# A change to a kernel

A Trainium2 kernel in raw Bass. Each change is traced through the code before it is run; then its result is given, and at the end why.

## The inputs

From the reference program:

~~~python
D_MODEL = 1024
BATCH = 1
SEQ = 256
DEPTH = 1
POOL_WIDTH = D_MODEL // 2
POOL_WINDOWS = (2, 4, 8, 16)
N_POOL_GROUPS = len(POOL_WINDOWS)
POOL_GROUP = POOL_WIDTH // N_POOL_GROUPS
N_HEADS = 8
HEAD_DIM = 64
ATTN_WIDTH = N_HEADS * HEAD_DIM
MOBA_BLOCK = 256
MOBA_TOPK = 3
Q_CHUNK = 32
D_FF = 4 * D_MODEL
N_BRANCHES = 2
IN_WIDTH = POOL_WIDTH + 3 * ATTN_WIDTH + N_BRANCHES * D_MODEL
EPS = 1e-6
NEG = -1e30
DEPTH_2 = 2
MIX_WIDTH = D_MODEL
CONV_WIDTH = MIX_WIDTH // 2
ATT_WIDTH = MIX_WIDTH - CONV_WIDTH
N_ATT_HEADS = ATT_WIDTH // HEAD_DIM
N_CONV_GROUPS = CONV_WIDTH // HEAD_DIM
CONV_K = 3
N_MEM = 256
N_XHEADS = 4
XHEAD_DIM = D_MODEL // N_XHEADS
D_FF_2 = 2816
Q_BLOCK = 128
IN_COLS = 3 * CONV_WIDTH + 3 * ATT_WIDTH + N_ATT_HEADS
SPLITS = [CONV_WIDTH, 2 * CONV_WIDTH, 3 * CONV_WIDTH,
          3 * CONV_WIDTH + ATT_WIDTH, 3 * CONV_WIDTH + 2 * ATT_WIDTH,
          3 * CONV_WIDTH + 3 * ATT_WIDTH]
_drawn_inputs = setup_inputs
def setup_inputs(seed=0):
    out = dict(first_inputs(seed))
    for name, value in second_inputs(seed + 1).items():
        if name != "x":
            out[name + "_2"] = value
    return out
def setup_inputs(seed=0):
    import zlib
    import numpy as np
    out = dict(_drawn_inputs(seed))
    spreads = {}
    factors = {'b_gate': 8.0,
     'pool_scale': 2.986,
     'norm_mix_post': 2.843,
     'norm_mlp_pre': 3.272,
     'norm_mlp_post': 3.352,
     'g_xattn_2': 7.108,
     'g_mem_2': 4.807}
    for name, (base, spread) in spreads.items():
        noise = np.random.default_rng([zlib.crc32(name.encode()), seed]).standard_normal(out[name].shape)
        drawn = base * np.exp(spread * noise) if base else spread * noise
        out[name] = __import__('jax').numpy.asarray(drawn.astype(out[name].dtype))
    for name, factor in factors.items():
        out[name] = (out[name] * factor).astype(out[name].dtype)
    return out
~~~

## The kernel

This version passes the check below. Parts that the changes do not touch are left out, as marked.

~~~python
from contextlib import ExitStack
import numpy as np
import concourse.bass as bass
from concourse import mybir
F32 = mybir.dt.float32
F32R = mybir.dt.float32r
ALU = mybir.AluOpType
ACT = mybir.ActivationFunctionType
AX = mybir.AxisListType
P = 128
D = 1024
S = 256
TOK = S // P
KT = D // P
BT = KT // 2
HEADS, DH = 8, 64
PAIRS = HEADS // 2
XH, XDH = 4, 256
# ... lines 19 to 25 left out
TRI = 3 * P
# ... lines 27 to 39 left out
B1_PE = ["pool_mean", "pool_mix", "Tq", "Tk", "S0", "PT0", "PV0", "S1", "PT1", "PV1", "S2", "PT2",
         "PV2", "S3", "PT3", "PV3", "To"]
B1_ACT = ["p", "q", "ypT_hi", "qT", "v", "exp0", "exp1", "exp2", "exp3",
          "sig0", "sig1", "sig2", "sig3", "oT_hi"]
# ... lines 44 to 58 stand in the diff
        assert len(set(names)) == len(names), names
    def upto(self, name, layer=0):
        return layer * len(self.names) + self.names.index(name) + 1
    def one(self, name):
        assert self.names[self.at] == name, (self.names[self.at], name)
        self.at += 1
        return 1
    def closed(self):
        assert self.at == len(self.names), self.names[self.at:]
def program(nc, x, mem, stream, cols, consts, sel, poolmat, poolw, gate_bias, post_gain, final_gain, out):
    with ExitStack() as ctx:
        def sb(name, shape, dt=F32):
            return ctx.enter_context(nc.sbuf_tensor(name, shape, dt))
# ... lines 72 to 81 left out
        ident = cst[:, 0:P]
# ... lines 83 to 88 left out
        colsA = sb("colsA", [P, C_B1 + LAYERS * L_COLS])
        colsL = sb("colsL", [P, L_COLS])
        gfin = sb("gfin", [P, D])
        scratch = sb("scratch", [P, D])
# ... lines 93 to 98 stand in the diff
        lf = sb("lf", [P, 4, TOK, HEADS])
        nlf = sb("nlf", [P, TOK, P])
        cT = sb("cT", [P, S], F32R)
        qk_tok = sb("qk_tok", [P, 2, TOK, 512])
# ... lines 103 to 106 left out
        cu = sb("cu", [P, 2, TOK, 512])
        zb_tok = sb("zb_tok", [P, TOK, 512])
        uT = sb("uT", [P, 4, 2 + S])
        accT = sb("accT", [P, 4, S])
        kTx = sb("kTx", [P, KT, S])
# ... lines 112 to 121 stand in the diff
        gates = [None] * 4
        gates[0] = kTx[:, 0:4, :].rearrange("p k n -> p (k n)").rearrange("p (t n) -> p t n", t=TOK)
        gates[1] = kTx[:, 4:8, :].rearrange("p k n -> p (k n)").rearrange("p (t n) -> p t n", t=TOK)
# ... lines 125 to 139 left out
        ps = ctx.enter_context(nc.psum_tensor("ps", [P, 8, 512], F32))
# ... lines 141 to 152 left out
        rstd = sem("rstd")
# ... lines 154 to 160 left out
        inv_T, inv_ready = sem("inv_T"), sem("inv_ready")
        alibi_ready = sem("alibi_ready")
        b_pe, b_act, b_dve = Steps(sem("b_pe"), B1_PE), Steps(sem("b_act"), B1_ACT), Steps(sem("b_dve"), B1_DVE)
        l_pe, l_act, l_dve = Steps(sem("l_pe"), L_PE), Steps(sem("l_act"), L_ACT), Steps(sem("l_dve"), L_DVE)
        ST_X, ST_MEM, ST_WOUT, ST_NORM1, ST_MLP, ST_LAYER = range(6)
        ST_FFN1, ST_MIX, ST_ATT, ST_CONV, ST_XAT, ST_FFN2, NST = range(7)
        T_FFN, T_MEM, T_MIX, T_CONV, T_ATT, T_XAT = range(6)
        SQ_TILE = (0, 0, 4)
        PER_LAYER_RES, PER_LAYER_TURN, PER_LAYER_QUARTERS, PER_LAYER_SUMS = 16, 6 * BT, 15, 10
        def rstd_done(i):
            return 3 * i + 3
        def in_layer(l, i):
            return l * NST + (ST_LAYER + i)
        def rs(tile, t):
            return stat[:, tile, 4 + t:5 + t]
# ... lines 176 to 180 left out
            return l * PER_LAYER_QUARTERS + (12 + 3 * i + q + 1)
        def sums_of(l, i):
# ... lines 183 to 188 stand in the diff
        def landed(r3, c):
            return r3 * 16 + (c // RING + 1) * 16
# ... lines 191 to 220 left out
        def _(pe):
            def mm(bank_ap, lh, rh, start, stop):
                return nc.tensor.matmul(bank_ap, lh, rh, start=start, stop=stop)
            def wide(r3, c, part, banks, tiles=None):
                pe.wait_ge(unit_lo, upto_unit(r3, c))
                wh = w_hi[:, slot(c), :].rearrange("p (k n) -> p k n", k=4)
                wl = w_lo[:, slot(c), :].rearrange("p (k n) -> p k n", k=4)
                for k in range(4):
                    kk = 4 * part + k
                    if tiles is not None and kk % 2 == 0:
                        pe.wait_ge(turn_lo, tiles + kk // 2 + 1)
                    for t in range(TOK):
                        hi, lo = xT_hi[:, kk, t * P:(t + 1) * P], xT_lo[:, kk, t * P:(t + 1) * P]
                        mm(ps[:, banks[t], :], hi, wh[:, k, :], kk == 0, False)
                        mm(ps[:, banks[t], :], hi, wl[:, k, :], False, False)
                        last = mm(ps[:, banks[t], :], lo, wh[:, k, :], False, kk == 7)
                last.then_inc(unit_used, 1)
            def tall(r3, c, k0, base, start, stop, hi, lo, tiles=None, between=None):
# ... lines 239 to 243 left out
                if tiles is not None:
                    pe.wait_ge(turn_lo, tiles + k0 // 2 + 1)
# ... lines 246 to 272 left out
            def flipped(r3, c, part, banks, tiles=None, half_sem=None):
                pe.wait_ge(unit_lo, upto_unit(r3, c))
                wh = w_hi[:, slot(c), :].rearrange("p (k n) -> p k n", k=4)
                wl = w_lo[:, slot(c), :].rearrange("p (k n) -> p k n", k=4)
                def one(k, f):
                    kk, cs = 4 * part + k, slice(f * P, (f + 1) * P)
                    o = ps[:, banks[f // 2], (f % 2) * S:(f % 2) * S + S]
                    mm(o, wh[:, k, cs], xT_hi[:, kk, :], kk == 0 and f % 2 == 0, False)
                    mm(o, wh[:, k, cs], xT_lo[:, kk, :], False, False)
                    return mm(o, wl[:, k, cs], xT_hi[:, kk, :], False, kk == KT - 1 and f % 2 == 1)
                if part == 0:
                    for k in range(4):
                        if tiles is not None and k % 2 == 0:
                            pe.wait_ge(turn_lo, tiles + k // 2 + 1)
                        for f in range(4):
                            last = one(k, f)
                else:
                    if tiles is not None:
                        pe.wait_ge(turn_lo, tiles + BT)
# ... lines 292 to 304 stand in the diff
                    if wait is not None:
                        wait(k)
# ... lines 307 to 311 left out
            def turn_half(src, banks, k0):
                for k in range(4):
                    for t in range(TOK):
                        last = nc.tensor.transpose(ps[:, banks[k // 2], (k % 2) * S + t * P:(k % 2) * S + (t + 1) * P],
                                                   src[:, t, (k0 + k) * P:(k0 + k + 1) * P], ident)
                return last
# ... lines 318 to 332 left out
            def values(hp):
                for e in range(2):
                    h = 2 * hp + e
                    pt = PTb[:, 2 * (hp % 2) + e, :]
                    c0 = TRI + e * DH
# ... lines 338 to 341 left out
            A, B, N = (0, 1), (2, 3), (4, 5, 6, 7)
# ... lines 343 to 366 left out
            turn_half(q_tok, (6, 7), 0).then_inc(b_pe.sem, b_pe.one("Tq"))
            wide(0, 7, 1, B)
            pe.wait_ge(b_dve.sem, BB("k"))
            turn_half(k_tok, (4, 5), 0).then_inc(b_pe.sem, b_pe.one("Tk"))
            for i in range(8):
# ... lines 372 to 377 left out
                if i % 2 == 0:
# ... lines 379 to 381 left out
                    else:
                        pe.wait_ge(b_act.sem, b_act.upto("qT"))
                        pe.wait_ge(b_dve.sem, BB("kT"))
# ... lines 385 to 389 left out
            def values3():
                pe.wait_ge(b_dve.sem, BB("PT3"))
                values(3).then_inc(b_pe.sem, b_pe.one("PV3"))
            tall(0, 16, 0, 0, True, False, sT_hi, sT_lo, between=values3)
            pe.wait_ge(b_dve.sem, BB("O3"))
            turn_half(o_tok, (6, 7), 0).then_inc(b_pe.sem, b_pe.one("To"))
            tall(0, 17, 2, 0, False, True, sT_hi, sT_lo)
            pe.wait_ge(b_dve.sem, BB("oT_lo"))
# ... lines 398 to 410 left out
                tall(r3, c, tile, 4, start, False, sT_hi, sT_lo)
                tall(r3, c + 1, tile + 2, 4, False, stop, sT_hi, sT_lo)
# ... lines 413 to 418 stand in the diff
                for b in range(3):
                    c = c0 + 6 + 4 * b
                    up(r * 4, c, r * 3, b + 2, A)
                    down1(r * 4, c + 2, r * 3, b + 1, SQ_TILE[(b + 2) % 3])
            down1(0, c0 + 30, 0, 7, SQ_TILE[2], stop=True)
            with pe.Fori(0, LAYERS) as l:
                def ffn(which, base):
# ... lines 426 to 430 left out
                    tl = turns_before(l, 0 if which == 0 else 5)
# ... lines 432 to 449 left out
                def wait_act(n):
                    pe.wait_ge(l_act.sem, l_act.upto(n, l))
                def wait_dve(n):
                    pe.wait_ge(l_dve.sem, l_dve.upto(n, l))
                ffn(0, B1_UNITS)
                L3 = l * (LAYER // 3)
# ... lines 456 to 465 stand in the diff
                for k in range(KT):
                    for t in range(TOK):
                        hi, lo = xT_hi[:, k, t * P:(t + 1) * P], xT_lo[:, k, t * P:(t + 1) * P]
                        mm(ps[:, 4 + t, 0:HEADS], hi, fh[:, k, :], k == 0, False)
# ... lines 470 to 540 stand in the diff
                for t in range(TOK):
                    for k in range(4):
                        last = mm(ps[:, 0, 2 * t:2 * t + 2], ysq[:, k, t * P:(t + 1) * P], ones[:, 0:2], k == 0, k == 3)
# ... lines 544 to 550 stand in the diff
                wait_act("V1")
                tall(L3, m0 + 23, 4, 0, True, False, sT_hi, sT_lo)
# ... lines 553 to 572 stand in the diff
                                      kTx[:, 2 * h + k, :], k == 0, k == 1)
                    last.then_inc(l_pe.sem, l_pe.one(f"SX{h}"))
                for h in range(XH):
# ... lines 576 to 580 left out
                    last.then_inc(l_pe.sem, l_pe.one(f"PX{h}"))
                for half in range(2):
# ... lines 583 to 593 left out
                    last.then_inc(l_pe.sem, l_pe.one(f"OX{half}"))
# ... lines 595 to 597 left out
                turn(xq_tok, N, wait=o_wait)
                tl = turns_before(l, 4)
# ... lines 600 to 605 left out
        def _(act):
            copy, square, exp = ACT.Copy, ACT.Square, ACT.Exp
            def round_unit(r3, c):
# ... lines 609 to 611 left out
                nc.scalar.activation(w_hi[:, slot(c), :], raw[:, slot(c), :], copy).then_inc(unit_hi, 1)
            def turn_round(before, banks, gain):
                for b in range(BT):
# ... lines 615 to 617 left out
                    else:
                        for k in (2 * b, 2 * b + 1):
                            last = nc.scalar.activation(xT_hi[:, k, :], tiles_of(banks[b])[:, k % 2, :], copy,
                                                        scale=gain[:, k:k + 1])
                    last.then_inc(turn_hi, 1)
            def squares(src, tile, before):
                for t in range(TOK):
# ... lines 625 to 630 left out
                    nc.scalar.activation(out_, ap, square, accum_out=stat[:, tile, t:t + 1]).then_inc(sums, 1)
# ... lines 632 to 648 left out
            A, B, N = (0, 1), (2, 3), (4, 5, 6, 7)
            res_t = lambda t: res[:, t, :]
            def used(r3, c):
                act.wait_ge(unit_used, upto_unit(r3, c))
            def projected(banks, dst, tile):
                for t in range(TOK):
                    last = nc.scalar.activation(dst(t), ps[:, banks[t], :], copy, scale=rs(tile, t))
                return last
# ... lines 657 to 681 left out
            nc.scalar.activation(sel_r[:], sel_in, copy).then_inc(sel_ready, 1)
            round_unit(0, 3)
            used(0, 1)
            act.wait_ge(rstd, rstd_done(ST_X))
# ... lines 686 to 692 left out
            for g in range(4):
                last = nc.scalar.activation(sT_hi[:, g, :], ps[:, 4 + g // 2, (g % 2) * S:(g % 2) * S + S], copy,
                                            scale=colsA[:, C_PSCALE + g:C_PSCALE + g + 1])
# ... lines 696 to 698 left out
            wait_pe1("Tq")
# ... lines 700 to 712 left out
            wait_pe1("To")
# ... lines 714 to 725 left out
            c0 = B1_UNITS - B1_MLP
            round_unit(0, c0 + 2)
            squares(res_t, T_FFN, 8)
            def sq_round(jr, j, tile):
                act.wait_ge(sq_ready, jr + j + 1)
                nc.scalar.activation(sT_hi[:, tile:tile + 4, :], sq, copy).then_inc(sq_hi, 1)
# ... lines 732 to 754 left out
            with act.Fori(0, LAYERS) as l:
                L3 = l * (LAYER // 3)
                def wait_pe(n):
                    act.wait_ge(l_pe.sem, l_pe.upto(n, l))
                def wait_dve(n):
                    act.wait_ge(l_dve.sem, l_dve.upto(n, l))
                def did(ins, n):
                    ins.then_inc(l_act.sem, l_act.one(n))
                def ffn(which, base):
# ... lines 764 to 774 left out
                    def hid_round(jr, j, k0=0):
                        act.wait_ge(hid_ready, fb + jr + (f0 + j + 1))
                        nc.scalar.activation(sT_hi[:, k0:k0 + 2, :], hid, copy).then_inc(hid_hi, 1)
# ... lines 778 to 803 left out
                def unit(i):
                    round_unit(L3, m0 + i)
                turn_round(turns_before(l, 1), N, colsL[:, L_MIX:L_MIX + KT])
# ... lines 807 to 821 stand in the diff
                did(nc.scalar.activation(lf[:, 3], lf[:, 2], ACT.Ln, bias=1.0), "fln")
                unit(8)
                used(L3, m0 + 6)
                did(projected(A, lambda t: v_tok[:, t, :], T_MIX), "v")
                unit(9)
                wait_pe("cT")
# ... lines 828 to 834 stand in the diff
                unit(12)
                unit(13)
# ... lines 837 to 846 stand in the diff
                unit(15)
                unit(16)
                unit(17)
                wait_dve("soft3")
                did(probs(3), "exp3")
                unit(18)
                wait_dve("y")
                for c in range(4):
# ... lines 855 to 862 stand in the diff
                    last = nc.scalar.activation(sT_hi[:, 4 + c, :], ps[:, 4 + c // 2, (c % 2) * S:(c % 2) * S + S], copy,
                                                scale=colsL[:, L_ATT + c:L_ATT + c + 1])
                did(last, "oT_hi")
# ... lines 866 to 870 left out
                did(projected(B, lambda t: Vx[:, t, 512:1024], T_MEM), "V1")
                for i in range(23, 27):
                    unit(i)
                turn_round(turns_before(l, 3), N, colsL[:, L_XAT:L_XAT + KT])
# ... lines 875 to 895 stand in the diff
                    wait_pe(f"PX{h}")
                    did(nc.scalar.activation(PTb[:, h, :], ps[:, 4 + h, :], copy), f"PX{h}")
# ... lines 898 to 905 left out
        def _(dve):
            sub, mul, add, mx = ALU.subtract, ALU.mult, ALU.add, ALU.max
            stt = nc.vector.scalar_tensor_tensor
# ... lines 909 to 925 left out
            def used(r3, c):
                dve.wait_ge(unit_used, upto_unit(r3, c))
            def projected(banks, dst, tile):
# ... lines 929 to 936 stand in the diff
                    for t, (o0, nk) in enumerate(((0, P), (P, S))):
# ... lines 938 to 955 left out
            A, B, N = (0, 1), (2, 3), (4, 5, 6, 7)
# ... lines 957 to 979 left out
            wait_pe1("Tk")
            did1(nc.vector.tensor_copy(kT, two_banks(4)), "kT")
# ... lines 982 to 1003 left out
            wait_pe1("PV3")
            did1(values_out(3), "O3")
            wait_act1("oT_hi")
# ... lines 1007 to 1034 left out
            def post_norm(stat_i, gain, name, before):
# ... lines 1036 to 1041 left out
                dve.wait_ge(rstd, rstd_done(stat_i))
                wait_own1(name)
                for q in range(4):
                    half, t = divmod(q, TOK)
                    r = res[:, t, half * 512:half * 512 + 512]
                    stt(out=r, in0=Pb[:, q, :], scalar=rs(T_MIX, t), in1=r, op0=mul, op1=add).then_inc(res_ready, 1)
            post_norm(ST_WOUT, gpost[:, 0:D], "postmix", 4)
            turn_rest(2 * BT, N, colsA[:, C_MLPPRE:C_MLPPRE + KT])
# ... lines 1050 to 1060 stand in the diff
                for half in range(2):
                    if half == 0:
# ... lines 1063 to 1065 left out
                    stt(out=tiles2(relu[:, half, :]), in0=tiles_of(banks[half]), scalar=0.0, in1=inv_both, op0=mx,
                        op1=mul).then_inc(relu_ready, 1)
                dve.wait_ge(relu_ready, 2 * (jr + j + 1))
                r = relu.rearrange("p a (k n) -> p (a k) n", k=2)
                nc.vector.tensor_tensor(sq, r, r, mul).then_inc(sq_ready, 1)
            def sq_rest(jr, j, tile):
# ... lines 1072 to 1077 stand in the diff
            rest_unit(0, c0 + 5)
            squared(0, c0 + 3, 0, 1, B)
            rest_unit(0, c0 + 6)
# ... lines 1081 to 1098 left out
            with dve.Fori(0, LAYERS) as l:
                L3 = l * (LAYER // 3)
                def wait_pe(n):
                    dve.wait_ge(l_pe.sem, l_pe.upto(n, l))
                def wait_act(n):
                    dve.wait_ge(l_act.sem, l_act.upto(n, l))
                def wait_own(n):
                    dve.wait_ge(l_dve.sem, l_dve.upto(n, l))
                def did(ins, n):
                    ins.then_inc(l_dve.sem, l_dve.one(n))
                def onto_res(i, last_unit, base, scale):
                    for q in range(4):
# ... lines 1111 to 1116 left out
                        stt(out=r, in0=ps[:, base + q, :], scalar=scale(t), in1=r, op0=mul, op1=add).then_inc(res_ready, 1)
                def ffn(which, base):
# ... lines 1119 to 1122 left out
                    def hidden(r3, c, jr, j, banks):
                        n = fb + jr + (f0 + j + 1)
                        dve.wait_ge(gate_done, n)
                        nc.vector.tensor_tensor(gate_scaled, tiles_of(banks[0]), inv_both, mul).then_inc(gate_by_rms, 1)
                        used(r3, c)
                        nc.vector.tensor_tensor(up_scaled, tiles_of(banks[1]), inv_both, mul).then_inc(up_by_rms, 1)
# ... lines 1129 to 1132 left out
                        nc.vector.tensor_tensor(hid, up_scaled, gate_act, mul).then_inc(hid_ready, 1)
                    def hid_rest(jr, j, k0=0):
# ... lines 1135 to 1141 stand in the diff
                    rest_unit(L3, base + 5)
                    hidden(L3, base + 3, 0, 1, B)
# ... lines 1144 to 1161 left out
                def unit(i):
                    rest_unit(L3, m0 + i)
# ... lines 1164 to 1174 stand in the diff
                    last = stt(out=lf[:, 0, t, :], in0=ps[:, 4 + t, 0:HEADS], scalar=rs(T_MIX, t),
                               in1=colsL[:, L_BF:L_BF + HEADS], op0=mul, op1=add)
# ... lines 1177 to 1180 left out
                wait_act("fln")
                for c in (0, 32):
                    last = stt(out=nlf[:, :, c:c + HEADS], in0=lf[:, 0], scalar=0.0, in1=lf[:, 3], op0=ALU.min, op1=sub,
# ... lines 1184 to 1191 stand in the diff
                unit(10)
                def masked(hp):
                    return maxima(hp, lambda e: mask)
                wait_pe("S0")
# ... lines 1196 to 1198 left out
                wait_act("exp0")
                did(inverse_sums(0), "rinv0")
# ... lines 1201 to 1212 stand in the diff
                did(masked(1), "soft1")
                unit(13)
                wait_act("exp1")
                did(inverse_sums(1), "rinv1")
                wait_pe("PT1")
                did(probs_T(1), "PT1")
                unit(14)
                wait_own("rinv1")
                wait_pe("S2")
# ... lines 1222 to 1234 left out
                wait_act("exp2")
                did(inverse_sums(2), "rinv2")
# ... lines 1237 to 1252 stand in the diff
                did(inverse_sums(3), "rinv3")
                wait_pe("PT3")
                did(probs_T(3), "PT3")
# ... lines 1256 to 1263 stand in the diff
                for c in range(4):
                    last = rest(sT_lo[:, c, :], accT[:, c, :], sT_hi[:, c, :], colsL[:, L_CONV + c:L_CONV + c + 1])
                did(last, "ycT_lo")
# ... lines 1267 to 1272 stand in the diff
                    last = rest(sT_lo[:, 4 + c, :], two_banks(4)[:, c, :], sT_hi[:, 4 + c, :],
                                colsL[:, L_ATT + c:L_ATT + c + 1])
                did(last, "oT_lo")
# ... lines 1276 to 1286 stand in the diff
                unit(23)
                unit(24)
                dve.wait_ge(rstd, rstd_done(in_layer(l, ST_CONV)))
# ... lines 1290 to 1295 left out
                wait_own("resconv")
                unit(25)
                unit(26)
                onto_res(2, (L3, m0 + 24), 0, lambda t: rs(T_ATT, t))
# ... lines 1300 to 1316 stand in the diff
                for h in (1, 3):
                    wait_pe(f"PX{h}")
                    did(nc.vector.tensor_copy(PTb[:, h, :], ps[:, 4 + h, :]), f"PX{h}")
                wait_own("rinvx")
# ... lines 1321 to 1333 left out
            dve.wait_ge(rstd, rstd_done(ST_LAYER + LAYERS * NST))
            dve.wait_ge(gfin_in, 32)
            for t in range(TOK):
                stt(out=out_tok[:, t, :], in0=res[:, t, :], scalar=rs(T_XAT, t), in1=gfin[:], op0=mul,
                    op1=mul).then_inc(fin_ready, 1)
        @block.gpsimd
        def _(pool):
# ... lines 1341 to 1345 left out
            def statistic(i, tile, width):
                total, mean, inv = (stat[:, tile, 2 * i_:2 * i_ + 2] for i_ in range(3))
                nc.gpsimd.tensor_tensor(mean, total, consts2[:, 0 if width == D else 1, :], ALU.mult).then_inc(rstd, 1)
                pool.wait_ge(rstd, rstd_done(i) - 2)
                nc.gpsimd.tensor_tensor(mean, mean, consts2[:, 2, :], ALU.add).then_inc(rstd, 1)
                pool.wait_ge(rstd, rstd_done(i) - 1)
                nc.gpsimd.tensor_tensor(inv, mean, consts2[:, 3, :], ALU.pow).then_inc(rstd, 1)
# ... lines 1353 to 1366 left out
            for i, n_sums, tile in ((ST_WOUT, 8, T_MIX), (ST_NORM1, 10, T_FFN), (ST_MLP, 14, T_MIX)):
                pool.wait_ge(sums, n_sums)
                if i != ST_NORM1:
                    nc.gpsimd.tensor_tensor(stat[:, T_MIX, 0:2], part[:, 0:2], part[:, 2:4], ALU.add).then_inc(part_sum, 1)
# ... lines 1371 to 1373 left out
            with pool.Fori(0, LAYERS) as l:
                pool.wait_ge(turn_lo, turns_before(l, 0))
                nc.gpsimd.tensor_copy(colsL[:], colsA[:, bass.ds(l * L_COLS + C_B1, L_COLS)]).then_inc(cols_ready, 1)
                for i, (tile, n_sum, width) in enumerate((
                        (T_FFN, 0, D), (T_MIX, 1, D), (T_ATT, 2, 512), (T_CONV, None, 512), (T_XAT, 3, D), (T_FFN, 4, D))):
                    if n_sum is None:
                        pool.wait_ge(l_dve.sem, l_dve.upto("ssq", l))
# ... lines 1381 to 1475 left out
~~~

## The check

Each version is built for the chip and then run in the instruction-level simulator with its race detector on. The run must end, and the outputs must be finite and agree with the reference within bounds. A version can fail by a data race, a semaphore race, a deadlock, NaN or inf, wrong values, a read of memory that it has not written, or a refusal by the build. The simulator fills memory that was never written with NaN and refuses most reads of bytes that still belong to an earlier tile.

## Change 1, to the kernel above

~~~diff
--- before.py
+++ after.py
@@ -44,15 +44,14 @@
 B1_DVE = ["yT", "ypT_lo", "k", "kT", "soft0", "gate0", "rinv0", "PT0", "O0", "soft1", "gate1", "rinv1", "PT1",
           "O1", "soft2", "gate2", "rinv2", "PT2", "O2", "soft3", "gate3", "rinv3", "PT3", "O3", "oT_lo",
           "m1", "m2q0", "m2q1", "mh0", "m2q2", "m2q3", "mh1", "postmix", "postmlp"]
-L_PE = ["Tq", "Tk", "cT", "S0", "PT0", "PV0", "S1", "PT1", "Tu", "PV1", "S2", "PT2", "PV2", "S3", "PT3",
-        "Tzb", "PV3", "To", "TK0", "TK1", "ssq", "TX0", "TX1", "SX0", "SX1", "SX2", "SX3",
-        "PX0", "PX1", "PX2", "PX3", "OX0", "OX1"]
-L_ACT = ["q", "qT", "fexp", "fln", "v", "cT_hi", "zc", "exp0", "exp1", "uT", "zb", "exp2", "exp3", "yc_hi", "ysq", "K1",
-         "oT_hi", "V1", "xq0", "xqT0", "xq1", "xexp0", "xexp1", "xexp2", "xexp3", "PX0", "PX2"]
-L_DVE = ["k", "f", "fabs", "logf", "kT", "cT", "pad", "soft0", "rinv0", "PT0", "u", "O0", "soft1", "rinv1", "PT1",
-         "O1", "soft2", "rinv2", "PT2", "cv0", "K0", "O2", "soft3", "cv1", "rinv3", "PT3", "cv2", "y", "ycT_lo", "O3",
-         "oT_lo", "V0", "KT0", "KT1", "ssq", "resconv", "xq1", "xqT1", "xm0", "xneg0", "xm1", "xneg1", "xm2", "xneg2",
-         "xm3", "xneg3", "rinvx", "PX1", "PX3", "xo0", "xo1"]
+L_PE = ["cT", "S0", "PT0", "PV0", "S1", "PT1", "PV1", "S2", "PT2", "PV2", "S3", "PT3", "PV3", "To", "ssq",
+        "XQ2", "SX0", "SX1", "SX2", "SX3", "PX0", "PX1", "PX2", "PX3", "OX0", "OX1"]
+L_ACT = ["fexp", "fln", "v", "cT_hi", "zc", "exp0", "exp1", "zb", "exp2", "exp3", "yc_hi", "ysq",
+         "oT_hi", "V1", "xqT0", "xexp0", "xexp1", "xexp2", "xexp3", "PX0", "PX2"]
+L_DVE = ["inv_sq", "qT", "kT", "f", "fabs", "logf", "cT", "pad", "soft0", "rinv0", "PT0", "zcs", "u", "O0", "soft1",
+         "rinv1", "PT1", "O1", "soft2", "rinv2", "PT2", "cv0", "KT0", "O2", "soft3", "zbs", "cv1", "rinv3", "PT3",
+         "cv2", "y", "ycT_lo", "O3", "KT1", "oT_lo", "V0", "ssq", "resconv", "xqT1", "xqT2",
+         "xm0", "xneg0", "xm1", "xneg1", "xm2", "xneg2", "xm3", "xneg3", "rinvx", "PX1", "PX3", "xo0", "xo1"]
 class Steps:
     def __init__(self, sem, names):
         self.sem, self.names, self.at = sem, names, 0
@@ -93,6 +92,7 @@
         stat = sb("stat", [P, 6, 6])
         soft = sb("soft", [P, 2, 16])
         inv_row = sb("inv_row", [P, S])
+        inv_sq, inv_mem = sb("inv_sq", [P, S]), sb("inv_mem", [P, S])
         part = sb("part", [P, 4])
         xmax = sb("xmax", [P, 2, 8])
         rinv = sb("rinv", [P, 16])
@@ -112,10 +112,10 @@
         Vx = sb("Vx", [P, TOK, D])
         q_tok, k_tok = qk_tok[:, 0], qk_tok[:, 1]
         qT, kT = qkT[:, 0], qkT[:, 1]
-        zc_tok, u_tok = cu[:, 0], cu[:, 1]
+        zcT = cu[:, 0].rearrange("p t n -> p (t n)").rearrange("p (c n) -> p c n", c=4)
+        zbT = zb_tok[:, :, :].rearrange("p t n -> p (t n)").rearrange("p (c n) -> p c n", c=4)
         xq_tok = qk_tok[:, :, :, :].rearrange("p a t n -> p (a t n)").rearrange("p (t n) -> p t n", t=TOK)
         xqT = qkT[:, :, :, :].rearrange("p a k n -> p (a k) n")
-        K_tok = cu[:, :, :, :].rearrange("p a t n -> p (a t n)").rearrange("p (t n) -> p t n", t=TOK)
         mem_tok = kTx[:, :, :].rearrange("p k n -> p (k n)").rearrange("p (t n) -> p t n", t=TOK)
         o_tok, ysq = q_tok, k_tok.rearrange("p t n -> p (t n)").rearrange("p (c n) -> p c n", c=4)
         gate_scaled, gate_act, up_scaled, hid = (tiles2(Pb[:, i, :]) for i in range(4))
@@ -183,6 +183,8 @@
             return l * PER_LAYER_SUMS + (14 + 2 * i + 2)
         def tiles_of(bank):
             return ps[:, bank, :].rearrange("p (k n) -> p k n", k=2)
+        def two_banks(b):
+            return ps[:, b:b + 2, :].rearrange("p b (k n) -> p (b k) n", k=2)
         block = ctx.enter_context(nc.Block())
         def slot(c):
             return c % RING
@@ -292,13 +294,14 @@
                     for f in range(4):
                         for k in range(4):
                             last = one(k, f)
-                        if f == 1:
+                        if f == 1 and half_sem is not None:
                             last.then_inc(half_sem, 1)
                 last.then_inc(unit_used, 1)
-            def inv_turn(stat_i):
+            def inv_turn(stat_i, tile=T_FFN, bank=4, c0=0):
                 pe.wait_ge(rstd, rstd_done(stat_i))
                 for t in range(TOK):
-                    last = nc.tensor.transpose(ps[:, 4, t * P:(t + 1) * P], rs(T_FFN, t).to_broadcast([P, P]), ident)
+                    last = nc.tensor.transpose(ps[:, bank, c0 + t * P:c0 + (t + 1) * P],
+                                               rs(tile, t).to_broadcast([P, P]), ident)
                 last.then_inc(inv_T, 1)
             def turn(src, banks, wait=None):
                 for k in range(KT):
@@ -413,6 +416,7 @@
             c0 = B1_UNITS - B1_MLP
             up(0, c0, 0, 0, A, tiles=2 * BT)
             inv_turn(ST_NORM1)
+            inv_turn(ST_MEM, T_MEM, c0=S)
             up(0, c0 + 2, 0, 1, B)
             down1(0, c0 + 4, 0, 0, 0, start=True)
             with pe.Fori(0, 2) as r:
@@ -456,10 +460,11 @@
                 m0 = B1_UNITS + FFN
                 turn(res, N, wait=lambda k: pe.wait_ge(res_ready, res_of(l, 0) - (2 if k < 4 else 0)))
                 tl = turns_before(l, 1)
-                wide(L3, m0, 0, A, tiles=tl)
-                wide(L3, m0 + 1, 1, A, tiles=tl)
-                wide(L3, m0 + 2, 0, B)
-                wide(L3, m0 + 3, 1, B)
+                flipped(L3, m0, 0, A, tiles=tl)
+                flipped(L3, m0 + 1, 1, A, tiles=tl)
+                inv_turn(in_layer(l, ST_MIX), T_MIX, 6)
+                flipped(L3, m0 + 2, 0, B)
+                flipped(L3, m0 + 3, 1, B)
                 pe.wait_ge(unit_lo, upto_unit(L3, m0 + 4))
                 fh = w_hi[:, slot(m0 + 4), 0:KT * HEADS].rearrange("p (k n) -> p k n", k=KT)
                 fl = w_lo[:, slot(m0 + 4), 0:KT * HEADS].rearrange("p (k n) -> p k n", k=KT)
@@ -470,71 +475,60 @@
                         mm(ps[:, 4 + t, 0:HEADS], hi, fl[:, k, :], False, False)
                         last = mm(ps[:, 4 + t, 0:HEADS], lo, fh[:, k, :], False, k == KT - 1)
                 last.then_inc(unit_used, 1)
-                wait_act("q")
+                wait_dve("qT")
                 wide(L3, m0 + 5, 0, A)
-                turn_half(q_tok, (6, 7), 0).then_inc(l_pe.sem, l_pe.one("Tq"))
                 wide(L3, m0 + 6, 1, A)
-                wait_dve("f")
-                turn_half(k_tok, (4, 5), 0).then_inc(l_pe.sem, l_pe.one("Tk"))
-                wide(L3, m0 + 7, 0, B)
-                wait_act("qT")
+                wait_dve("kT")
+                flipped(L3, m0 + 7, 0, B)
                 wait_dve("logf")
                 mm(ps[:, 6, 0:S], nlf[:, 0, :], upto, True, False)
                 mm(ps[:, 6, P:S], nlf[:, 1, :], upto[:, 0:P], False, True).then_inc(l_pe.sem, l_pe.one("cT"))
-                wide(L3, m0 + 8, 1, B)
+                flipped(L3, m0 + 8, 1, B)
                 wait_dve("cT")
                 scores(0, True).then_inc(l_pe.sem, l_pe.one("S0"))
                 wait_act("v")
-                wide(L3, m0 + 9, 0, A)
+                flipped(L3, m0 + 9, 0, A)
                 wait_act("exp0")
                 prob_turn(0).then_inc(l_pe.sem, l_pe.one("PT0"))
-                wide(L3, m0 + 10, 1, A)
+                flipped(L3, m0 + 10, 1, A)
                 wait_dve("PT0")
                 values(0).then_inc(l_pe.sem, l_pe.one("PV0"))
                 scores(1, True).then_inc(l_pe.sem, l_pe.one("S1"))
                 wait_act("zc")
-                wide(L3, m0 + 11, 0, B)
+                flipped(L3, m0 + 11, 0, B)
                 wait_act("exp1")
                 prob_turn(1).then_inc(l_pe.sem, l_pe.one("PT1"))
-                wait_dve("u")
-                turn_half(u_tok, (6, 7), 0).then_inc(l_pe.sem, l_pe.one("Tu"))
-                wide(L3, m0 + 12, 1, B)
+                flipped(L3, m0 + 12, 1, B)
                 wait_dve("PT1")
                 values(1).then_inc(l_pe.sem, l_pe.one("PV1"))
                 scores(2, True).then_inc(l_pe.sem, l_pe.one("S2"))
                 pe.wait_ge(mem_in, l * 16 + 32)
                 def mem_wait(k):
-                    if k == 0:
-                        wait_act("uT")
                     if k == 4:
                         wait_act("zb")
                 turn(mem_tok, (6, 7, 2, 3), wait=mem_wait)
                 tl = turns_before(l, 2)
-                wide(L3, m0 + 13, 0, A, tiles=tl)
+                wait_dve("u")
+                flipped(L3, m0 + 13, 0, A, tiles=tl)
                 wait_act("exp2")
                 prob_turn(2).then_inc(l_pe.sem, l_pe.one("PT2"))
-                wide(L3, m0 + 14, 1, A, tiles=tl)
+                flipped(L3, m0 + 14, 1, A, tiles=tl)
                 wait_dve("PT2")
                 values(2).then_inc(l_pe.sem, l_pe.one("PV2"))
                 scores(3, True).then_inc(l_pe.sem, l_pe.one("S3"))
-                wide(L3, m0 + 15, 0, B)
+                flipped(L3, m0 + 15, 0, B)
                 wait_act("exp3")
                 prob_turn(3).then_inc(l_pe.sem, l_pe.one("PT3"))
-                turn_half(zb_tok, (6, 7), 0).then_inc(l_pe.sem, l_pe.one("Tzb"))
-                wide(L3, m0 + 16, 1, B)
+                flipped(L3, m0 + 16, 1, B)
                 wait_dve("PT3")
                 values(3).then_inc(l_pe.sem, l_pe.one("PV3"))
-                wait_dve("K0")
+                wait_dve("KT0")
                 wide(L3, m0 + 17, 0, A)
                 wait_dve("O3")
                 turn_half(o_tok, (4, 5), 0).then_inc(l_pe.sem, l_pe.one("To"))
                 wide(L3, m0 + 18, 1, A)
-                wait_dve("y")
-                turn_half(K_tok, (6, 7), 0).then_inc(l_pe.sem, l_pe.one("TK0"))
-                wait_act("K1")
+                wait_dve("KT1")
                 wide(L3, m0 + 19, 0, B)
-                wait_dve("KT0")
-                turn_half(K_tok, (6, 7), 4).then_inc(l_pe.sem, l_pe.one("TK1"))
                 wide(L3, m0 + 20, 1, B)
                 wait_act("ysq")
                 wait_dve("V0")
@@ -544,7 +538,6 @@
                 last.then_inc(l_pe.sem, l_pe.one("ssq"))
                 wait_dve("ycT_lo")
                 wait_dve("oT_lo")
-                wait_dve("KT1")
                 tall(L3, m0 + 21, 0, 4, True, False, sT_hi, sT_lo)
                 tall(L3, m0 + 22, 2, 4, False, True, sT_hi, sT_lo)
                 wait_dve("ssq")
@@ -553,20 +546,16 @@
                 tall(L3, m0 + 24, 6, 0, False, True, sT_hi, sT_lo)
                 turn(res, N, wait=lambda k: pe.wait_ge(res_ready, res_of(l, 1) - (2 if k < 4 else 0)))
                 tl = turns_before(l, 3)
-                wide(L3, m0 + 25, 0, A, tiles=tl)
-                wide(L3, m0 + 26, 1, A, tiles=tl)
-                wide(L3, m0 + 27, 0, B)
-                wait_act("xq0")
-                turn_half(xq_tok, (4, 5), 0).then_inc(l_pe.sem, l_pe.one("TX0"))
-                wide(L3, m0 + 28, 1, B)
-                wait_dve("xq1")
-                wait_act("xq1")
-                turn_half(xq_tok, (6, 7), 4).then_inc(l_pe.sem, l_pe.one("TX1"))
+                flipped(L3, m0 + 25, 0, A, tiles=tl)
+                flipped(L3, m0 + 26, 1, A, tiles=tl)
+                flipped(L3, m0 + 27, 0, B)
+                l_pe.one("XQ2")
+                flipped(L3, m0 + 28, 1, B, half_sem=l_pe.sem)
                 for h in range(XH):
                     if h == 0:
                         wait_act("xqT0")
-                    if h == 2:
-                        wait_dve("xqT1")
+                    elif h > 1:
+                        wait_dve(f"xqT{h - 1}")
                     for t in range(TOK):
                         for k in range(2):
                             last = mm(ps[:, h, t * S:(t + 1) * S], xqT[:, 2 * h + k, t * P:(t + 1) * P],
@@ -807,15 +796,10 @@
                 unit(2)
                 squares(res_t, T_MIX, sums_of(l, 1) - 2)
                 unit(3)
-                act.wait_ge(rstd, rstd_done(in_layer(l, ST_MIX)))
-                used(L3, m0 + 1)
-                did(projected(A, lambda t: q_tok[:, t, :], T_MIX), "q")
                 unit(4)
                 unit(5)
                 unit(6)
                 unit(7)
-                wait_pe("Tq")
-                did(nc.scalar.activation(qT, ps[:, 6:8, :].rearrange("p b (k n) -> p (b k) n", k=2), copy, scale=DH ** -0.5), "qT")
                 wait_dve("fabs")
                 did(nc.scalar.activation(lf[:, 2], lf[:, 1], exp, scale=-1.0), "fexp")
                 act.wait_ge(l_act.sem, l_act.upto("fexp", l))
@@ -828,7 +812,7 @@
                 did(nc.scalar.activation(cT[:], ps[:, 6, 0:S], copy), "cT_hi")
                 unit(10)
                 used(L3, m0 + 8)
-                did(projected(B, lambda t: zc_tok[:, t, :], T_MIX), "zc")
+                did(nc.scalar.activation(zcT, two_banks(2), copy), "zc")
                 unit(11)
                 wait_dve("soft0")
                 did(probs(0), "exp0")
@@ -837,10 +821,8 @@
                 wait_dve("soft1")
                 did(probs(1), "exp1")
                 unit(14)
-                wait_pe("Tu")
-                did(nc.scalar.activation(uT[:, :, 2:2 + S], ps[:, 6:8, :].rearrange("p b (k n) -> p (b k) n", k=2), copy), "uT")
                 used(L3, m0 + 12)
-                did(projected(B, lambda t: zb_tok[:, t, :], T_MIX), "zb")
+                did(nc.scalar.activation(zbT, two_banks(2), copy), "zb")
                 turn_round(turns_before(l, 2), (6, 7, 2, 3), colsL[:, L_MEM:L_MEM + KT])
                 wait_dve("soft2")
                 did(probs(2), "exp2")
@@ -855,8 +837,6 @@
                     last = nc.scalar.activation(sT_hi[:, c, :], accT[:, c, :], copy, scale=colsL[:, L_CONV + c:L_CONV + c + 1])
                 did(last, "yc_hi")
                 did(nc.scalar.activation(ysq, accT[:, :, :], square), "ysq")
-                used(L3, m0 + 16)
-                did(projected(B, lambda t: K_tok[:, t, 512:1024], T_MEM), "K1")
                 unit(19)
                 wait_pe("To")
                 for c in range(4):
@@ -875,21 +855,16 @@
                 unit(27)
                 squares(res_t, T_XAT, sums_of(l, 3) - 2)
                 unit(28)
+                used(L3, m0 + 26)
+                did(nc.scalar.activation(xqT[:, 0:4, :], two_banks(0), copy, scale=XDH ** -0.5), "xqT0")
+                unit(29)
+                unit(30)
                 act.wait_ge(rstd, rstd_done(in_layer(l, ST_XAT)))
-                used(L3, m0 + 26)
-                did(projected(A, lambda t: xq_tok[:, t, 0:512], T_XAT), "xq0")
-                unit(29)
-                wait_pe("TX0")
-                did(nc.scalar.activation(xqT[:, 0:4, :], ps[:, 4:6, :].rearrange("p b (k n) -> p (b k) n", k=2), copy,
-                                         scale=XDH ** -0.5), "xqT0")
-                unit(30)
-                used(L3, m0 + 28)
-                did(nc.scalar.activation(xq_tok[:, 0, 512:1024], ps[:, 2, :], copy, scale=rs(T_XAT, 0)), "xq1")
                 for h in range(XH):
                     wait_dve(f"xneg{h}")
                     for t in range(TOK):
                         last = nc.scalar.activation(Pb[:, h, t * S:(t + 1) * S], ps[:, h, t * S:(t + 1) * S], exp,
-                                                    bias=xmax[:, 1, 2 * h + t:2 * h + t + 1],
+                                                    scale=rs(T_XAT, t), bias=xmax[:, 1, 2 * h + t:2 * h + t + 1],
                                                     accum_out=soft[:, 1, 8 * t + h:8 * t + h + 1])
                     did(last, f"xexp{h}")
                 for h in (0, 2):
@@ -929,8 +904,6 @@
                 for t in range(TOK):
                     last = nc.vector.tensor_scalar(dst(t), ps[:, banks[t], :], rs(tile, t), None, mul)
                 return last
-            def two_banks(b):
-                return ps[:, b:b + 2, :].rearrange("p b (k n) -> p (b k) n", k=2)
             def maxima(hp, bias):
                 for e in range(2):
                     h = 2 * hp + e
@@ -1050,11 +1023,13 @@
             c0 = B1_UNITS - B1_MLP
             rest_unit(0, c0 + 2)
             rest_unit(0, c0 + 3)
-            def inv_copy(n):
+            def inv_copy(n, bank=4):
                 dve.wait_ge(inv_T, n)
-                nc.vector.tensor_copy(inv_row[:], ps[:, 4, 0:S]).then_inc(inv_ready, 1)
+                nc.vector.tensor_copy(inv_row[:], ps[:, bank, 0:S]).then_inc(inv_ready, 1)
                 dve.wait_ge(inv_ready, n)
-            inv_both = inv_row[:, :].unsqueeze(1).to_broadcast([P, 2, S])
+            def over(row, n):
+                return row[:, :].unsqueeze(1).to_broadcast([P, n, S])
+            inv_both = over(inv_row, 2)
             def squared(r3, c, jr, j, banks):
                 if j:
                     dve.wait_ge(sq_lo, jr + j)
@@ -1072,6 +1047,8 @@
                 dve.wait_ge(sq_hi, jr + j + 1)
                 rest(sT_lo[:, tile:tile + 4, :], sq, sT_hi[:, tile:tile + 4, :]).then_inc(sq_lo, 1)
             inv_copy(1)
+            dve.wait_ge(inv_T, 2)
+            nc.vector.tensor_copy(inv_mem[:], ps[:, 4, S:2 * S]).then_inc(inv_ready, 1)
             squared(0, c0 + 1, 0, 0, A)
             rest_unit(0, c0 + 4)
             sq_rest(0, 0, 0)
@@ -1135,7 +1112,7 @@
                         dve.wait_ge(hid_hi, fb + jr + (f0 + j + 1))
                         rest(sT_lo[:, k0:k0 + 2, :], hid, sT_hi[:, k0:k0 + 2, :]).then_inc(hid_lo, 1)
                     rest_unit(L3, base + 3)
-                    inv_copy(l * 2 + (2 + which))
+                    inv_copy(l * 3 + (3, 5)[which])
                     rest_unit(L3, base + 4)
                     hidden(L3, base + 1, 0, 0, A)
                     hid_rest(0, 0)
@@ -1164,11 +1141,14 @@
                 turn_rest(turns_before(l, 1), N, colsL[:, L_MIX:L_MIX + KT])
                 unit(2)
                 unit(3)
+                inv_copy(l * 3 + 4, 6)
+                did(nc.vector.tensor_tensor(inv_sq[:], inv_row[:], inv_row[:], mul), "inv_sq")
+                used(L3, m0 + 1)
+                did(stt(out=qT, in0=two_banks(0), scalar=DH ** -0.5, in1=over(inv_row, 4), op0=mul, op1=mul), "qT")
                 unit(4)
                 unit(5)
-                dve.wait_ge(rstd, rstd_done(in_layer(l, ST_MIX)))
                 used(L3, m0 + 3)
-                did(projected(B, lambda t: k_tok[:, t, :], T_MIX), "k")
+                did(nc.vector.tensor_tensor(kT, two_banks(2), over(inv_row, 4), mul), "kT")
                 unit(6)
                 used(L3, m0 + 4)
                 for t in range(TOK):
@@ -1184,8 +1164,6 @@
                                reverse1=True)
                 did(last, "logf")
                 unit(8)
-                wait_pe("Tk")
-                did(nc.vector.tensor_copy(kT, two_banks(4)), "kT")
                 unit(9)
                 wait_act("cT_hi")
                 did(nc.vector.tensor_tensor(cT[32:64, :], ps[32:64, 6, 0:S], cT[32:64, :].bitcast(F32), sub), "cT")
@@ -1201,12 +1179,12 @@
                 wait_pe("PT0")
                 did(probs_T(0), "PT0")
                 unit(12)
+                wait_act("zc")
+                wait_own("inv_sq")
+                did(nc.vector.tensor_tensor(zcT, zcT, over(inv_sq, 4), mul), "zcs")
                 used(L3, m0 + 10)
-                wait_act("zc")
-                for t in range(TOK):
-                    last = stt(out=u_tok[:, t, :], in0=ps[:, A[t], :], scalar=rs(T_MIX, t), in1=zc_tok[:, t, :],
-                               op0=mul, op1=mul)
-                did(last, "u")
+                wait_own("zcs")
+                did(nc.vector.tensor_tensor(uT[:, :, 2:2 + S], two_banks(0), zcT, mul), "u")
                 wait_own("rinv0")
                 wait_pe("S1")
                 did(values_out(0), "O0")
@@ -1237,16 +1215,17 @@
                 wait_pe("PT2")
                 did(probs_T(2), "PT2")
                 unit(16)
-                wait_act("uT")
-                wait_own("pad")
+                wait_own("u")
                 did(conv(0), "cv0")
                 used(L3, m0 + 14)
-                did(projected(A, lambda t: K_tok[:, t, 0:512], T_MEM), "K0")
+                did(nc.vector.tensor_tensor(kTx[:, 0:4, :], two_banks(0), over(inv_mem, 4), mul), "KT0")
                 wait_own("rinv2")
                 wait_pe("S3")
                 did(values_out(2), "O2")
                 did(masked(3), "soft3")
                 unit(17)
+                wait_act("zb")
+                did(nc.vector.tensor_tensor(zbT, zbT, over(inv_row, 4), mul), "zbs")
                 wait_own("cv0")
                 did(conv(1), "cv1")
                 wait_act("exp3")
@@ -1256,8 +1235,7 @@
                 wait_own("cv1")
                 did(conv(2), "cv2")
                 wait_own("cv2")
-                wait_pe("Tzb")
-                did(nc.vector.tensor_tensor(accT[:, :, :], accT[:, :, :], two_banks(6), mul), "y")
+                did(nc.vector.tensor_tensor(accT[:, :, :], accT[:, :, :], zbT, mul), "y")
                 unit(18)
                 wait_act("yc_hi")
                 wait_own("y")
@@ -1267,6 +1245,8 @@
                 wait_pe("PV3")
                 wait_own("rinv3")
                 did(values_out(3), "O3")
+                used(L3, m0 + 16)
+                did(nc.vector.tensor_tensor(kTx[:, 4:8, :], two_banks(2), over(inv_mem, 4), mul), "KT1")
                 unit(19)
                 wait_act("oT_hi")
                 for c in range(4):
@@ -1276,11 +1256,7 @@
                 unit(20)
                 used(L3, m0 + 18)
                 did(projected(A, lambda t: Vx[:, t, 0:512], T_MEM), "V0")
-                wait_pe("TK0")
-                did(nc.vector.tensor_copy(kTx[:, 0:4, :], two_banks(6)), "KT0")
                 unit(21)
-                wait_pe("TK1")
-                did(nc.vector.tensor_copy(kTx[:, 4:8, :], two_banks(6)), "KT1")
                 unit(22)
                 wait_pe("ssq")
                 did(nc.vector.tensor_copy(stat[:, T_CONV, 0:2], ps[:, 0, 0:4:2]), "ssq")
@@ -1300,17 +1276,18 @@
                 turn_rest(turns_before(l, 3), N, colsL[:, L_XAT:L_XAT + KT])
                 for i in range(27, 31):
                     unit(i)
+                wait_pe("XQ2")
+                did(nc.vector.tensor_scalar(xqT[:, 4:6, :], tiles_of(2), XDH ** -0.5, None, mul), "xqT1")
                 used(L3, m0 + 28)
-                did(nc.vector.tensor_scalar(xq_tok[:, 1, 512:1024], ps[:, 3, :], rs(T_XAT, 1), None, mul), "xq1")
-                wait_pe("TX1")
-                did(nc.vector.tensor_scalar(xqT[:, 4:8, :], two_banks(6), XDH ** -0.5, None, mul), "xqT1")
+                did(nc.vector.tensor_scalar(xqT[:, 6:8, :], tiles_of(3), XDH ** -0.5, None, mul), "xqT2")
+                dve.wait_ge(rstd, rstd_done(in_layer(l, ST_XAT)))
                 for h in range(XH):
                     wait_pe(f"SX{h}")
                     did(nc.vector.tensor_reduce(xmax[:, 0, 2 * h:2 * h + 2], ps[:, h, :].rearrange("p (t n) -> p t n", t=2),
                                                 AX.X, mx), f"xm{h}")
                     wait_own(f"xm{h}")
-                    did(nc.vector.tensor_scalar(xmax[:, 1, 2 * h:2 * h + 2], xmax[:, 0, 2 * h:2 * h + 2], -1.0, None, mul),
-                        f"xneg{h}")
+                    did(stt(out=xmax[:, 1, 2 * h:2 * h + 2], in0=xmax[:, 0, 2 * h:2 * h + 2], scalar=-1.0,
+                            in1=stat[:, T_XAT, 4:6], op0=mul, op1=mul), f"xneg{h}")
                 wait_act("xexp3")
                 did(nc.vector.reciprocal(rinv[:].rearrange("p (t h) -> p t h", t=2)[:, :, 0:XH],
                                          soft[:, 1, :].rearrange("p (t h) -> p t h", t=2)[:, :, 0:XH]), "rinvx")
~~~

### Trace

1. Hunks in order.
- Step lists: L_PE loses Tq, Tk, Tu, Tzb, TK0/1, TX0/1 and gains XQ2. L_ACT and L_DVE are rewritten.
- New SBUF buffers `inv_sq` and `inv_mem`, [P, 256] each. `zcT` and `zbT` are feature-major views; K_tok is gone.
- `two_banks` moves to outer scope.
- `flipped` accepts no half_sem. `inv_turn` takes tile, bank and c0.
- Prologue PE: a second `inv_turn(ST_MEM, T_MEM, c0=S)` into bank 4.
- Layer PE: q, k, zc, u, zb, K and xq become `flipped`; `inv_turn(..., T_MIX, 6)` is added and the half turns of q, k, u, zb, K and xq are removed.
- ACT: raw copies for zc and zb, raw xqT0, and a scale in the xexp step.
- DVE: `inv_copy(n, bank)`, `inv_mem` copy, inv_sq, qT, kT, zcs, u, KT0, zbs, KT1, xqT1, xqT2, and xneg with the statistic.

2. Step order. L_DVE begins inv_sq, qT, kT, f, and the code issues them so. Then zcs, u, O0; cv0, KT0, O2, soft3, zbs, cv1; y, ycT_lo, O3, KT1, oT_lo, V0; xqT1, xqT2, xm0, xneg0. All match. In L_ACT, zc precedes exp0 and zb follows exp1, as issued. In L_PE, `l_pe.one("XQ2")` sits after ssq and before SX0, and its single increment comes from `flipped(..., half_sem=l_pe.sem)` at f==1. The counts agree.

3. Does `flipped` accumulate correctly? At part 0, k=0, f=0 starts the bank and f=1 does not start. By the Trainium skill's PSUM page, the start clears the bits of the whole bank, so f=1's first write overwrites and later ones add. Banks[1] does the same with f=2 and 3. Output is [feature, token], 4 × 256 over two banks, which `two_banks` reads as [P, 4, 256]. Shapes agree.

4. inv_T counts. Prologue gives 2. Layer l adds ffn0 = 3l+3, mix = 3l+4, ffn1 = 3l+5. The waits are `l * 3 + (3, 5)[which]` and `inv_copy(l * 3 + 4, 6)`. For l=0: 3, 4, 5; for l=1: 6, 7, 8. inv_ready gets 1 from inv_copy(1), 2 from the inv_mem copy, then 3. The numbers close.

5. Bank 6 in the layer. `turn(res, N)` fills banks 4 to 7. `flipped(m0+1, 1, A, tiles=tl)` waits `turn_lo` for tl+4, so every tile has been read before inv_turn writes bank 6. The next writer printed is the cT matmul, after `wait_dve("logf")`; logf follows the bank-6 copy on DVE. No overlap there.

6. Banks 0 to 3 in the layer. qT reads A, and PE waits for it before `wide(m0+5)`. kT reads B, waited before m0+7. v frees A before m0+9; zc frees B before m0+11; u frees A before m0+13. zb is waited at k==4 of the memory turn, where banks 2 and 3 begin. m0+17 waits KT0, m0+19 waits KT1. Each reuse has its wait.

7. kTx written early. mem_tok aliases kTx and PE reads it in the memory turn. KT0 waits used(m0+14) and KT1 used(m0+16), both later than that turn in PE's program order, and matmuls complete in order. The alias is safe.

8. Values. qT and kT get 1/rms per token through inv_row. u is raw u × raw zc × inv_sq, which is two factors of inv. zb is scaled by inv_row before y, and ffn(1) overwrites inv_row only later. K uses inv_mem, from T_MEM, which the printed layer statistics never rewrite. The cross scores stay raw: exp has scale rs and bias −max·rs, consistent because rs is positive. `stat[:, T_XAT, 4:6]` is [P, 2], matching xmax. conv(0) waits u, later than pad in DVE's count. Values agree.

9. Cross attention banks. XQ2 fires after f=0 and 1, which live in bank 2; PE then writes bank 3 while DVE reads `tiles_of(2)`. Different banks, so no conflict. SX2 waits xqT1, SX3 waits xqT2, and SX0 waits xqT0, which has read banks 0 and 1. Closed.

10. Prologue, bank 4. PE issues:
`inv_turn(ST_NORM1)` → two transposes into `ps[:, 4, 0:256]`, then inv_T = 1;
`inv_turn(ST_MEM, T_MEM, c0=S)` → two transposes into `ps[:, 4, 256:512]`, then inv_T = 2.
DVE issues `inv_copy(1)`: `dve.wait_ge(inv_T, 1)`, then `tensor_copy(inv_row[:], ps[:, 4, 0:S])`. Only afterwards comes `dve.wait_ge(inv_T, 2)`.
Does anything hold the second pair until the first copy has read? Its only wait is `pe.wait_ge(rstd, rstd_done(ST_MEM))` = 6, and the preceding call waited rstd_done(ST_NORM1) = 12 on the same semaphore. It is already met. PE does not wait on inv_ready here.
Does anything hold the copy until inv_T = 2? Its wait is 1. Neither side is ordered.

11. Do disjoint columns help? The bytes 0:1024 and 1024:2048 of bank 4 differ, but both sit in the same 2 KiB bank on all 128 partitions. The Trainium skill's PSUM page says a TensorE write with a VectorE read in one bank × quadrant collides even at disjoint columns, and must be guarded by bank. The kernel itself observes this elsewhere: DVE waits `S1` before `values_out(0)`, although PV0 alone would make the values ready. The transposes follow immediately on PE, exactly when inv_T = 1 releases DVE, so an overlap in time is realistic as well as unordered.

12. After that point, does bank 4's next user matter? The inv_mem copy waits inv_T ≥ 2 and precedes `squared`, and the body of down1 is left out. Nothing printed shows a further fault.

13. Weighing. Layer counts, aliases, values and bank reuse close. The one open place is the prologue's bank 4: the read released by inv_T = 1 is unordered against the second inv_turn's writes on every schedule, though whether the cycles coincide depends on timing. It comes before any layer code. The forecast is a PSUM bank conflict, reported as a data race.

Verdict before the run: it fails with a data race (chance of passing: 24 in 100).

### Result

The version failed with a data race.

~~~text
PsumBankConflict: PSUM bank conflict (core 0): DVE READ(ps) and the earlier PE WRITE(ps) both use PSUM bank 4, partitions 0-31, and nothing orders them: the earlier instruction is PE instruction #824 and engine DVE is only synchronized with PE instructions through #822.
Prior Instruction I-1020 :  PE Matmult out=[dt.float32@ps_set+2432:[[4096, 128], [1, 128]]] in=[dt.float32@cst_set:[[1152, 128], [1, 128]], dt.float32@stat_set+11:[[36, 128], [0, 128]]] start_tensor_calc=True stop_tensor_calc=True is_transpose=True tile_size=(128, 128) tile_position=(0, 0)  update:S[inv_T]++1
Current Instruction I-5917 : DVE TensorCopy wait:S[inv_T]>=1 out=[dt.float32@inv_row_set:[[256, 128], [1, 256]]] in=[dt.float32@ps_set+2048:[[4096, 128], [1, 256]]]  update:S[inv_ready]++1
~~~

## Trying a fix

Step 10 found this: PE #824, writing at `ps_set+2432`, is the second `inv_turn`'s last transpose, while the DVE copy waits only `S[inv_T]>=1`, covering PE through #822. Waiting for 2 before `inv_copy(1)` orders both bank-4 reads after both pairs and keeps every count.

~~~diff
--- before.py
+++ after.py
@@ -1047,6 +1047,6 @@
                 dve.wait_ge(sq_hi, jr + j + 1)
                 rest(sT_lo[:, tile:tile + 4, :], sq, sT_hi[:, tile:tile + 4, :]).then_inc(sq_lo, 1)
+            dve.wait_ge(inv_T, 2)
             inv_copy(1)
-            dve.wait_ge(inv_T, 2)
             nc.vector.tensor_copy(inv_mem[:], ps[:, 4, S:2 * S]).then_inc(inv_ready, 1)
             squared(0, c0 + 1, 0, 0, A)
~~~

With `inv_T` at 2, all four transposes have completed before DVE first reads bank 4, so neither copy meets those writes. PE issues both pairs without waiting on `inv_ready`, so the earlier wait makes no cycle, and later counts stay 3, 4, 5. The remaining risk is a layer fault hidden so far, likely around left-out attention code or memory-tile banks; the printed reuses all have waits. Chance of passing: 83 in 100.

The patched version passed the check.

The pass confirms that both bank-4 reads now follow both pairs, though the patched version was not run on a chip. The patch cures the fault and keeps every part of the change. It gives up only releasing the first copy before the second pair ends, which one shared bank allows only when the second pair waits for that copy. The wait for 1 inside `inv_copy(1)` is now already met. The printed lines show no other place to mend.

## Why change 1 failed

The deciding rule is on the Trainium skill's PSUM page: a TensorE write and a VectorE read of one bank × quadrant must be ordered, even at disjoint columns. Before the change the prologue had one `inv_turn`, so `inv_T >= 1` covered the last write of the pair. On a chip, overlap in time raises PSUM_COLLISION and mostly gives the reader wrong data, by that page; this version was not run on one.

The trace in hindsight. Steps 10 and 11 decided it, with the right cause, and what they say of the order in bank 4 holds. The 6 and 12 for rstd recount correctly, as do the layer counts 3, 4, 5 for inv_T.

Step 12 rested on the left-out body of `down1`. The patched version leaves both pairs and both copies in bank 4 and changes no layer line, so its pass bears out step 12 and the layer checks in steps 2 to 9 for the simulator. Step 11's remark that an overlap in time is realistic is an estimate; the message reports missing order and does not show a simultaneous access. Its example of `S1` and `values_out(0)` rests on left-out lines, since the banks that `scores` and `values` write are not printed.

To carry over. When a change adds a second TensorE write beside an existing one in the same PSUM bank and 32-partition quadrant, check whether the reader's wait covers the last write there or the later write waits for the read; disjoint columns of the bank do not help.
